# A change to a kernel

A Trainium2 kernel in Tile for eight cores. Each change is traced through the code before it is run; then its result is given, and at the end why.

## The inputs

From the reference program:

~~~python
D_MODEL = 2048
BATCH = 1
SEQ = 256
DEPTH = 1
N_META = 16
N_HEADS = 8
N_KV_HEADS = 2
HEAD_DIM = 128
ATTN_WIDTH = N_HEADS * HEAD_DIM
KV_WIDTH = N_KV_HEADS * HEAD_DIM
N_IDX_HEADS = 16
IDX_DIM = 64
TOPK_MAX = 256
CONV_WIDTH = D_MODEL // 2
CONV_K = 3
D_FF = 5632
ROPE_THETA = 500000.0
ROT_DIV = 4
Q_BLOCK = 128
EPS = 1e-6
kernel_name = "hybrid_dsa_shortconv_macaron_block"
SPLITS = [ATTN_WIDTH, KV_WIDTH, KV_WIDTH, N_IDX_HEADS * IDX_DIM, IDX_DIM, N_IDX_HEADS,
          CONV_WIDTH, CONV_WIDTH, CONV_WIDTH, D_MODEL, D_MODEL]
IN_COLS = int(sum(SPLITS))
SPLIT_POINTS = [int(v) for v in np.cumsum(SPLITS)[:-1]]
_drawn_inputs = setup_float32
def setup_float32(seed: int = 0) -> dict:
    key = jax.random.key(0)
    ks = jax.random.split(key, 20)
    f32 = jnp.float32
    def w(k, shape, fan_in):
        return jax.random.normal(k, shape, f32) * (fan_in ** -0.5)
    def gain(k, shape):
        return 1.0 + 0.02 * jax.random.normal(k, shape, f32)
    L = DEPTH
    return {
        "x": jax.random.normal(ks[0], (BATCH, SEQ, D_MODEL), f32),
        "meta_tokens": jax.random.normal(ks[1], (N_META, D_MODEL), f32),
        "ffn1_norm_g": gain(ks[2], (L, D_MODEL)),
        "ffn1_w_gate": w(ks[3], (L, D_MODEL, D_FF), D_MODEL),
        "ffn1_w_up": w(ks[4], (L, D_MODEL, D_FF), D_MODEL),
        "ffn1_w_down": w(ks[5], (L, D_FF, D_MODEL), D_FF),
        "mix_norm_g": gain(ks[6], (L, D_MODEL)),
        "w_in": w(ks[7], (L, D_MODEL, IN_COLS), D_MODEL),
        "q_norm_g": gain(ks[8], (L, HEAD_DIM)),
        "k_norm_g": gain(ks[9], (L, HEAD_DIM)),
        "conv_w": w(ks[10], (L, CONV_K, CONV_WIDTH), CONV_K),
        "conv_b": 0.01 * jax.random.normal(ks[11], (L, CONV_WIDTH), f32),
        "w_attn_branch": w(ks[12], (L, ATTN_WIDTH, D_MODEL), ATTN_WIDTH),
        "w_conv_branch": w(ks[13], (L, CONV_WIDTH, D_MODEL), CONV_WIDTH),
        "w_out": w(ks[14], (L, D_MODEL, D_MODEL), D_MODEL),
        "ffn2_norm_g": gain(ks[15], (L, D_MODEL)),
        "ffn2_w_gate": w(ks[16], (L, D_MODEL, D_FF), D_MODEL),
        "ffn2_w_up": w(ks[17], (L, D_MODEL, D_FF), D_MODEL),
        "ffn2_w_down": w(ks[18], (L, D_FF, D_MODEL), D_FF),
    }
def setup_float32(seed=0):
    import zlib
    import numpy as np
    out = dict(_drawn_inputs(seed))
    spreads = {}
    factors = {'ffn1_norm_g': 4.243,
     'q_norm_g': 84.061,
     'k_norm_g': 27.85,
     'conv_b': 48.138,
     'ffn2_norm_g': 7.819}
    for name, (base, spread) in spreads.items():
        noise = np.random.default_rng([zlib.crc32(name.encode()), seed]).standard_normal(out[name].shape)
        drawn = base * np.exp(spread * noise) if base else spread * noise
        out[name] = __import__('jax').numpy.asarray(drawn.astype(out[name].dtype))
    for name, factor in factors.items():
        out[name] = (out[name] * factor).astype(out[name].dtype)
    return out
def setup_inputs():
    return {k: jnp.asarray(v).astype(jnp.bfloat16) for k, v in setup_float32(0).items()}
~~~

## The kernel

This version passes the check below. Parts that the changes do not touch are left out, as marked.

~~~python
import ml_dtypes
import numpy as np
import concourse.bass as bass
import concourse.tile as tile
from concourse import mybir
BF = mybir.dt.bfloat16
FH = mybir.dt.float16
F32 = mybir.dt.float32
ACT = mybir.ActivationFunctionType
ALU = mybir.AluOpType
AX = mybir.AxisListType
ALLC = ("core_a", "core_b", "hbm")
T = 272
NM = 16
NT = 256
# ... lines 16 to 22 stand in the diff
        "ffn1_w_up": (None, None, ALLC),
        "ffn1_w_down": (None, ALLC, None),
        "ffn2_w_gate": (None, None, ALLC),
        "ffn2_w_up": (None, None, ALLC),
# ... lines 27 to 31 left out
        "w_attn_branch": (None, None, ALLC),
        "w_conv_branch": (None, None, ALLC),
        "w_out": (None, None, ALLC),
# ... lines 35 to 51 left out
def _tables():
# ... lines 53 to 55 left out
    sel = (p[:, None] % 32 == p[None, :] % 32).astype(np.float32)
# ... lines 57 to 61 left out
    for c in range(8):
# ... lines 63 to 70 left out
        percore.append(np.concatenate([cos, sin, rot, cm], axis=1))
        pcf.append(np.tile(np.array([[kk, 1.0 - kk, EPS * kk + (1.0 - kk), 0.0]], np.float32), (128, 1)))
    bf = np.float16
    return common.astype(bf), np.concatenate(percore, 0).astype(bf), np.concatenate(pcf, 0)
def kernel(tc: tile.TileContext, ins: dict, outs: list) -> None:
# ... lines 76 to 83 left out
    SYNC = mybir.DependencyInfo(mybir.DependencyClass.Sync, mybir.DependencyReason.DATA)
    x = ins["x"][0, :, :]
    out = outs[0][0, :, :]
    w_in = ins["w_in"][0, :, :]
    pid_sp = nc.sync.partition_id()
    pid_dve = nc.vector.partition_id()
    with (
# ... lines 91 to 110 stand in the diff
        xm = sb([16, 2048], BF, "xm", "big1")
        xa = sb([128, 2048], BF, "xa", "s4a")
        xb = sb([128, 2048], BF, "xb", "s4b")
        identb = sb([128, 128], BF, "identb")
        vr1 = sb([16, 128], BF, "vr1")
        vr = sb([10, 128], BF, "vr")
# ... lines 117 to 119 left out
        xs_m = sb([16, 256], BF, "xs_m")
        xs = sb([128, 2, 256], BF, "xs")
        g = nc.gpsimd
        nc.scalar.dma_start(out=identb[:], in_=ident_d[:, :])
        nc.scalar.dma_start(out=vr1[:], in_=ins["ffn1_norm_g"][0, :].rearrange("(k p) -> k p", p=128))
        for i in range(2):
            c = slice(i * 1024, (i + 1) * 1024)
# ... lines 127 to 130 left out
        ident = com[:, 0:128]
        sel = com[:, 128:256]
        rotA, rotI = com[:, 256:384], com[:, 384:512]
        cosA, sinA = com[:, 512:768], com[:, 768:1024]
        cosI, sinI = com[:, 1024:1280], com[:, 1280:1536]
        maskI = com[:, 1536:1540]
        cosK, sinK, rotK, cmask = pct[:, 0:272], pct[:, 272:544], pct[:, 544:672], pct[:, 672:944]
# ... lines 138 to 149 left out
        def gu_weights(f, atag):
            wg, wu = ins[f + "_w_gate"][0, :, :], ins[f + "_w_up"][0, :, :]
            wA, wB = [], []
            for i in range(4):
# ... lines 154 to 156 left out
                wA.append(t)
            if f == "ffn1":
                small_loads()
            for i in range(4):
                t = wp.tile([128, 4, 2, 448], BF, name=f"{f}B{i}", tag=f"wB{i}")
                for s, w in enumerate((wg, wu)):
                    for kk in range(2):
                        r0 = i * 512 + kk * 256
                        wdma(t[:, 2 * kk : 2 * kk + 2, s, :], w[r0 : r0 + 256, 256:704].rearrange("(k p) c -> p k c", p=128))
                wB.append(t)
            wC = ap_.tile([128, 16, 2, 64], BF, name=f"{f}C", tag="kv_all")
# ... lines 168 to 171 left out
        wd1 = []
        for j in range(6):
            n = 128 if j < 5 else 64
            t = wp.tile([n, 2048], BF, name=f"wd1_{j}", tag=f"wd{j}")
# ... lines 176 to 192 stand in the diff
        kva = (1 - hi4) * (1024 + 128 * pid_sp) + hi4 * 2560
        kvb0 = kva + (1 - hi4) * 64
        kva = nc.s_assert_within(kva, 1024, 2560)
# ... lines 196 to 220 stand in the diff
        nc.vector.memset(onesc[:], 1.0 / 2048)
        ones8 = sb([8, 128], FH, "ones8")
        nc.vector.memset(ones8[:], 1.0)
        ones128 = sb([128, 128], FH, "ones128")
        nc.vector.memset(ones128[:], 1.0 / 128)
        epsc = sb([128, 1], F32, "epsc")
        nc.vector.memset(epsc[:], EPS)
        gps = ps("gps", BF)
        nc.tensor.transpose(gps[:, 0:16], vr1[:, :], identb[0:16, 0:16])
        g1T = sb([128, 16], F32, "g1T")
        nc.vector.tensor_copy(g1T[:], gps[:, 0:16])
        xT = sb([128, 16, T], FH, "xT")
        hid = sb([128, 6, T], FH, "hid")
        pA = [ps(f"f1a{i}") for i in range(4)]
        def x_tiles(k0):
            pt = ps(f"xt{k0}", BF)
            for i in range(2):
                k = k0 + i
                o = i * T
                nc.tensor.transpose(pt[:, o : o + 16], xm[:, k * 128 : (k + 1) * 128], identb[0:16, 0:16])
                nc.tensor.transpose(pt[:, o + 16 : o + 144], xa[:, k * 128 : (k + 1) * 128], identb)
                nc.tensor.transpose(pt[:, o + 144 : o + 272], xb[:, k * 128 : (k + 1) * 128], identb)
            for i in range(2):
                k = k0 + i
                if i:
                    nc.scalar.activation(xT[:, k, :], pt[:, i * T : (i + 1) * T], ACT.Copy, scale=g1T[:, k : k + 1])
                else:
                    nc.vector.tensor_scalar(xT[:, k, :], pt[:, i * T : (i + 1) * T], g1T[:, k : k + 1], None, ALU.mult)
        def groupA(k0):
            for k in range(k0, k0 + 2):
                for s in range(2):
                    for jj in range(2):
                        mm(pA[2 * jj + s][:, 0:T], w1A[k // 4][:, k % 4, s, jj * 128 : (jj + 1) * 128], xT[:, k, :], start=k == 0, stop=k == 15)
        x_tiles(0)
        x_tiles(2)
        for k0 in range(4, 16, 2):
            x_tiles(k0)
            groupA(k0 - 4)
# ... lines 259 to 261 left out
        nc.vector.memset(ssq[:], 1.0)
        for i, (t, n) in enumerate(((xm, 16), (xa, 128), (xb, 128))):
            junk = sb([128, 2048], BF, f"junk{i}", "big0")
            nc.scalar.activation(junk[:n, :], t[:n, :], ACT.Square, accum_out=ssq[:n, i : i + 1])
        rt = sb([128, 3], F32, "rt")
        nc.scalar.activation(rt[:], ssq[:], ACT.Sqrt, bias=epsc[:], scale=1.0 / 2048)
        nc.vector.reciprocal(rt[:], rt[:])
        r1p = ps("r1p")
        for i, (n, c0) in enumerate(((16, 0), (128, 16), (128, 144))):
            dg = tmp([128, 128], F32, "dgx", "dgp")
            nc.vector.tensor_scalar(dg[:n, :n], identb[:n, :n], rt[:n, i : i + 1], None, ALU.mult)
            mm(r1p[:, c0 : c0 + n], ones_f[:n, :], dg[:n, :n], start=True, stop=True)
        r1 = sb([128, T], F32, "r1")
        nc.vector.tensor_copy(r1[:], r1p[:, 0:T])
        def swiglu(pg, pu, rg, ru, o, n, N):
            g1 = tmp([128, T], F32, "g1")
            u1 = tmp([128, T], F32, "u1")
            s1 = tmp([128, T], F32, "s1")
            nc.vector.tensor_tensor(g1[:n, :N], pg, rg, ALU.mult)
            nc.scalar.activation(s1[:n, :N], g1[:n, :N], ACT.Silu)
            nc.vector.tensor_tensor(u1[:n, :N], pu, ru, ALU.mult)
            nc.vector.tensor_tensor(o, s1[:n, :N], u1[:n, :N], ALU.mult)
        for jj in range(2):
            swiglu(pA[2 * jj][:, 0:T], pA[2 * jj + 1][:, 0:T], r1[:], r1[:], hid[:, jj, :], 128, T)
        for jj in range(2):
            pg, pu = ps(f"f1g{jj}"), ps(f"f1u{jj}")
            for s, p_ in enumerate((pg, pu)):
                for k in range(16):
                    mm(p_[:, 0:T], w1B[k // 4][:, k % 4, s, jj * 128 : (jj + 1) * 128], xT[:, k, :], start=k == 0, stop=k == 15)
            swiglu(pg[:, 0:T], pu[:, 0:T], r1[:], r1[:], hid[:, 2 + jj, :], 128, T)
        ph = ps("f1h")
        for k in range(16):
            mm(ph[:, 0:T], w1B[k // 4][:, k % 4, 0, 256:384], xT[:, k, :], start=k == 0, stop=k == 15)
        pu4 = ps("f1u4")
        for k in range(16):
            mm(pu4[:, 0:T], w1B[k // 4][:, k % 4, 1, 256:384], xT[:, k, :], start=k == 0, stop=k == 15)
        swiglu(ph[:, 0:T], pu4[:, 0:T], r1[:], r1[:], hid[:, 4, :], 128, T)
        p5 = ps("f1h5")
        for k in range(16):
            mm(p5[:, 0:T], w1C[:, k, :, :], xT[:, k, :], start=k == 0, stop=k == 15)
        swiglu(p5[0:64, 0:T], p5[64:128, 0:T], r1[0:64, :], r1[64:128, :], hid[0:64, 5, :], 64, T)
        vps = ps("vps", BF)
# ... lines 304 to 318 stand in the diff
        g.tensor_scalar(onesK[:], ones128[:], pcf[:, 0:1], None, ALU.mult)
        rotAg = sb([128, 128], FH, "rotAg")
        g.tensor_scalar(rotAg[:], rotA, vT[:, 20:21], None, ALU.mult)
        rotKg = sb([128, 128], FH, "rotKg")
        g.tensor_scalar(rotKg[:], rotK, gke[:], None, ALU.mult)
        cosAg = sb([128, NT], FH, "cosAg")
        g.tensor_scalar(cosAg[:], cosA, vT[:, 20:21], None, ALU.mult)
        cosKg = sb([128, T], FH, "cosKg")
        g.tensor_scalar(cosKg[:], cosK, gke[:], None, ALU.mult)
        rs_srcs = sb([128, 2, 8, T], FH, "rs_src", "xT")
        rs_src = [rs_srcs[:, j] for j in range(2)]
        rsr = [sb([128, 8, T], FH, f"rsr{j}", f"big{j}") for j in range(2)]
        h1all = [sb([128, 8, T], FH, f"h1all{j}") for j in range(2)]
        ss_all = sb([8, 2, T], BF, "ss_all")
        qi_in = sb([128, 8, 32], FH, "qi_in")
        q_in = sb([128, 8, 32], FH, "q_in")
        kv_all = sb([128, 8, T], FH, "kv_all")
        conv_all = sb([128, 8, NT], FH, "conv_all", "s4a")
        o_all = sb([128, 8, NT], FH, "o_all", "s4b")
# ... lines 338 to 345 stand in the diff
                r = sems.pop()
# ... lines 347 to 480 stand in the diff
                maskI.unsqueeze(1).unsqueeze(3).to_broadcast([128, 2, 4, 2]), ALU.mult,
            )
            wsel = sb([128, 2, 2], F32, "wsel")
# ... lines 484 to 512 stand in the diff
                    nc.scalar.activation(rl[:], dp[:, 0:T], ACT.Relu)
                else:
                    nc.vector.tensor_scalar(rl[:], dp[:, 0:T], 0.0, None, ALU.max)
                rls.append(rl)
            for i in range(4):
                mm(iscp[:, 0:T], selw[:, i, :], rls[i][:], start=i == 0, stop=i == 3)
            work = sb([128, T], F32, "work")
            nc.vector.scalar_tensor_tensor(work[:], cmask, BIG, iscp[:, 0:T], ALU.mult, ALU.add)
            for it in range(8):
                m8 = tmp([128, 8], F32, "m8")
                nc.vector.max(out=m8[:], in_=work[:])
# ... lines 524 to 531 stand in the diff
                nc.scalar.copy(zc[:, 0:NT], zt[nm])
                zm = tmp([128, T], F32, "zm")
                g.tensor_tensor(zm[:, 0:NT], zc[:, 0:NT], r2x, ALU.mult)
                th = sb([128, NT], FH, f"th_{nm}")
                nc.scalar.activation(th[:], zm[:, 0:NT], ACT.Tanh, scale=0.5)
# ... lines 537 to 548 stand in the diff
                    nc.tensor.transpose(vp[0:n, kt * 128 : (kt + 1) * 128], kv_all[:, 2 + gg, kt * 128 : kt * 128 + n], ident)
                nc.scalar.copy(v_[:, 0:2, :], vp[:, 0:256].rearrange("p (a b) -> p a b", a=2))
                nc.scalar.copy(v_[0:16, 2, :], vp[0:16, 256:384])
# ... lines 552 to 558 stand in the diff
                nc.scalar.copy(tv[:, 0:NT], yp[:, 0:NT])
                t1_ = tmp([128, T], F32, "tv1", "zm")
                g.tensor_scalar(t1_[:, 0:NT], gates[f"gv{m}"][:], 1.0, None, ALU.add)
                g.tensor_tensor(yc[:, m, :], t1_[:, 0:NT], tv[:, 0:NT], ALU.mult)
            o_s = sb([128, 8, 32], FH, "o_s")
            scale = float(128 ** -0.5)
            for gg in range(2):
                sm = tmp([128, T], F32, "sm")
                nc.vector.scalar_tensor_tensor(sm[:], mb[:], BIG, sps[gg][:, 0:T], ALU.mult, ALU.add)
# ... lines 568 to 570 left out
                nc.vector.tensor_scalar(nb[:], mx[:], -scale, None, ALU.mult)
                P = tmp([128, T], FH, "P")
                sme = tmp([128, 1], F32, "sme")
                nc.scalar.activation(P[:], sm[:], ACT.Exp, bias=nb[:], scale=scale, accum_out=sme[:])
                rs_ = tmp([128, 1], F32, "rs_")
# ... lines 576 to 596 stand in the diff
                nc.vector.scalar_tensor_tensor(t1_[:, 0:NT], gates[f"ga{m}"][:], 1.0, yp[:, 0:NT], ALU.add, ALU.mult)
                mg = tmp([128, NT], FH, "mg", "sq")
                nc.vector.tensor_tensor(mg[:], t1_[:, 0:NT], yc[:, m, :], ALU.add)
                send(mg_all[m][:], mg[:], repeat=AG)
        w2A, w2B, w2C = gu_weights("ffn2", "wi")
        wd2 = []
        for j in range(6):
            n = 128 if j < 5 else 64
            t = wp.tile([n, 8, 256], BF, name=f"wd2_{j}", tag=f"wd{j}")
            for h in range(2):
                wdma(t[:, 4 * h : 4 * h + 4, :], ins["ffn2_w_down"][0, :, :].rearrange("(r f) c -> f r c", r=8)[j * 128 : j * 128 + n, 4 * h : 4 * h + 4, :])
            wd2.append(t)
        h2all = [sb([128, 8, NT], FH, f"h2all{j}", f"big{j}") for j in range(2)]
        ss_all2 = sb([8, 2, T], BF, "ss_all2")
        hid2 = [wp.tile([128 if j < 5 else 64, 8, NT], FH, name=f"hid2_{j}", tag=f"wA{j}" if j < 4 else f"wi{j}") for j in range(6)]
        ot_alls = sb([128, 2, 8, NT], BF, "ot_all", "xT")
        ot_all = [ot_alls[:, t] for t in range(2)]
        so2 = [t[:] for t in (*h2all, ss_all2, *hid2)] + ot_all
        with tc.collective(replica_groups=groups, shared_outs=so2, sems=11) as cc:
            sems = list(cc.sems)
            def send(dst, src, repeat=None, rearrange=None):
# ... lines 618 to 627 stand in the diff
                        mm(wps_[m][:, 0:NT], wo[R // 4][:, (2 * R + j) % 8, m * 128 : (m + 1) * 128], mg_all[j][:, R, :], start=j == 0 and R == 0, stop=j == 1 and R == 7)
            for m in range(2):
                nc.vector.scalar_tensor_tensor(h2f[:, m, :], wps_[m][:, 0:NT], 0.5, h1f[:, m, 16:T], ALU.mult, ALU.add)
                hg = tmp([128, NT], FH, "hg")
                nc.scalar.activation(hg[:], h2f[:, m, :], ACT.Copy, scale=vT[:, 18 + m : 19 + m])
                send(h2all[m][:], hg[:], repeat=AG)
                sq = tmp([128, NT], BF, "sq")
                nc.scalar.activation(sq[:], h2f[:, m, :], ACT.Square)
                mm(ssp2[0:1, 0:NT], onesc[:], sq[:], start=m == 0, stop=m == 1)
                g.tensor_copy(h2b[:, m, :], h2f[:, m, :])
            ss = tmp([1, 2, T], BF, "ss")
# ... lines 639 to 645 stand in the diff
                    k = 2 * R + piece
                    rhs = h2all[piece][:, R, :]
                    st = piece == 0 and R == 0
                    en = piece == 1 and R == 7
# ... lines 650 to 653 left out
                    else:
                        mm(bank[:, 0:NT], w2C[:, k, :, :], rhs, start=st, stop=en)
                        continue
                    mm(bank[:, 0:NT], wt[:, 0, :], rhs, start=st, stop=en, skip_group_check=True)
# ... lines 658 to 664 stand in the diff
            nc.scalar.activation(r3[:], mps[:, 0:NT], ACT.Sqrt, bias=epsc[:])
            nc.vector.reciprocal(r3[:], r3[:])
            for jt in range(6):
                gu2(jt, 1)
                b = banks[jt]
                n = 128 if jt < 5 else 64
                hs = tmp([128, NT], FH, "hs", "hg")
                if jt < 5:
                    swiglu(b[:, 0:NT], b[:, NT : 2 * NT], r3[:], r3[:], hs[:], 128, NT)
                else:
                    swiglu(b[0:64, 0:NT], b[64:128, 0:NT], r3[0:64, :], r3[64:128, :], hs[0:64, :], 64, NT)
                send(hid2[jt][:], hs[0:n, :], repeat=AG)
# ... lines 677 to 683 stand in the diff
                for jt in range(6):
                    n = 128 if jt < 5 else 64
                    for R in range(8):
                        mm(po[:, 0:NT], hid2[jt][0:n, R, ts_], wd2[jt][0:n, R, :], start=False, stop=jt == 5 and R == 7, skip_group_check=True)
                os_ = tmp([128, NT], BF, "os_", "hg")
                nc.scalar.activation(os_[:], po[:, 0:NT], ACT.Copy, scale=0.5)
                send(ot_all[tt], os_[:], repeat=AG)
                nc.sync.dma_start(out=out[ts_, :].rearrange("p (r c) -> p r c", r=8), in_=ot_all[tt])
~~~

## The check

Each version is built for the chip and then run in the instruction-level simulator with its race detector on. The run must end, and the outputs must be finite and agree with the reference within bounds. A version can fail by a data race, a semaphore race, a deadlock, NaN or inf, wrong values, a read of memory that it has not written, or a refusal by the build. The simulator fills memory that was never written with NaN and refuses most reads of bytes that still belong to an earlier tile. Tile gives a tile its slot at its first write; tiles of one tag take their slots in the order in which the code first writes them, while other ready work may be reordered; a deadlock over slots is found when the kernel is built.

## Change 1, to the kernel above

~~~diff
--- before.py
+++ after.py
@@ -16,7 +16,6 @@
 EPS = 1e-6
 BIG = -1e30
 REP = -3e38
-INFLIGHT = 3
 def input_shard_spec():
     return {
         "ffn1_w_gate": (None, None, ALLC),
@@ -91,20 +90,27 @@
         tc.tile_pool(name="wts", bufs=1) as wp,
         tc.tile_pool(name="act", bufs=1) as ap_,
         tc.tile_pool(name="tmp", bufs=2) as tp,
-        tc.psum_pool(name="psum", bufs=8) as pp,
+        tc.psum_pool(name="psum", bufs=1) as pp,
     ):
         def sb(shape, dt, name, tag=None):
             return ap_.tile(shape, dt, name=name, tag=tag or name)
         def tmp(shape, dt, name, tag=None, bufs=None):
             kw = {} if bufs is None else {"bufs": bufs}
             return tp.tile(shape, dt, name=name, tag=tag or name, **kw)
-        def ps(name, dt=F32):
-            return pp.tile([128, 512 if dt == F32 else 1024], dt, name=name, tag="ps")
+        rr = [0]
+        def ps(name, dt=F32, bank=None):
+            if bank is None:
+                bank = rr[0] % 8
+                rr[0] += 1
+            return pp.tile([128, 512 if dt == F32 else 1024], dt, name=name, tag=f"b{bank}")
         hist = []
-        def wdma(o, i):
+        window = [6]
+        def wdma(o, i, after=None):
             d = nc.sync.dma_start(out=o, in_=i)
-            if len(hist) >= INFLIGHT:
-                tc.add_manual_dep(d.ins, hist[-INFLIGHT].ins.name, SYNC, reason="weight stream window")
+            if len(hist) >= window[0]:
+                tc.add_manual_dep(d.ins, hist[-window[0]].ins.name, SYNC, reason="weight stream window")
+            if after is not None:
+                tc.add_manual_dep(d.ins, after.ins.name, SYNC, reason="weight stream gate")
             hist.append(d)
             return d
         mm = nc.tensor.matmul
@@ -176,17 +182,16 @@
             for c in range(0, 2048, 1024):
                 wdma(t[:, c : c + 1024], ins["ffn1_w_down"][0, j * 128 : j * 128 + n, c : c + 1024])
             wd1.append(t)
-        def win_tile(name, lo, width, tag):
+        def win_tile(name, lo, width, tag, after=None):
             n = 16 * 128 // width
             ts = []
             for i in range(0, 16, n):
                 t = wp.tile([128, n, width], BF, name=f"{name}{i}", tag=tag[len(ts)])
                 for h in range(0, n, n // 2):
                     r0 = (i + h) * 128
-                    wdma(t[:, h : h + n // 2, :], w_in[r0 : r0 + n * 64, bass.ds(lo, width)].rearrange("(k p) c -> p k c", p=128))
+                    wdma(t[:, h : h + n // 2, :], w_in[r0 : r0 + n * 64, bass.ds(lo, width)].rearrange("(k p) c -> p k c", p=128), after)
                 ts.append(t)
             return lambda k, c0: ts[k // n][:, k % n, c0 : c0 + 128]
-        w_qi = win_tile("w_qi", 1536 + pid_sp * 128, 128, ["wi0"])
         w_kvt = wp.tile([128, 16, 128], BF, name="w_kv", tag="wi1")
         w_kv = lambda k, c0: w_kvt[:, k, :]
         hi4 = pid_sp >> 2
@@ -196,25 +201,11 @@
         kvb = nc.s_assert_within(kvb0, 1024, 2560)
         for s, lo in enumerate((kva, kvb)):
             wdma(w_kvt[:, :, s * 64 : (s + 1) * 64], w_in[:, bass.ds(lo, 64)].rearrange("(k p) c -> p k c", p=128))
+        w_qi = win_tile("w_qi", 1536 + pid_sp * 128, 128, ["wi0"])
         w_wi = wp.tile([128, 16, 16], BF, name="w_wi")
         wdma(w_wi[:], w_in[:, 2624:2640].rearrange("(k p) c -> p k c", p=128))
         w_q = win_tile("w_q", pid_sp * 128, 128, ["wi2"])
         w_xc = win_tile("w_xc", 2640 + pid_sp * 128, 128, ["wi3"])
-        w_gc = win_tile("w_gc", 4688 + pid_sp * 128, 128, ["wi4"])
-        w_gb = win_tile("w_gb", 3664 + pid_sp * 128, 128, ["wi5"])
-        w_ga = win_tile("w_ga", 5712 + pid_sp * 256, 256, ["wA0", "wA1"])
-        w_gv = win_tile("w_gv", 7760 + pid_sp * 256, 256, ["wA2", "wA3"])
-        wcb = wp.tile([128, 8, 256], BF, name="wcb", tag="wd0")
-        for h in range(2):
-            wdma(wcb[:, 4 * h : 4 * h + 4, :], ins["w_conv_branch"][0, h * 512 : h * 512 + 512, :].rearrange("(k p) c -> p k c", p=128))
-        wab = wp.tile([128, 8, 256], BF, name="wab", tag="wd1")
-        for h in range(2):
-            wdma(wab[:, 4 * h : 4 * h + 4, :], ins["w_attn_branch"][0, h * 512 : h * 512 + 512, :].rearrange("(k p) c -> p k c", p=128))
-        wo = [wp.tile([128, 8, 256], BF, name=f"wo{i}", tag=f"wd{2 + i}") for i in range(2)]
-        for i in range(2):
-            for h in range(2):
-                r0 = i * 1024 + h * 512
-                wdma(wo[i][:, 4 * h : 4 * h + 4, :], ins["w_out"][0, r0 : r0 + 512, :].rearrange("(k p) c -> p k c", p=128))
         ones_f = sb([128, 128], F32, "ones_f")
         nc.vector.memset(ones_f[:], 1.0)
         onesc = sb([128, 1], BF, "onesc")
@@ -304,15 +295,6 @@
         nc.tensor.transpose(vps[:, 0:10], vr[:, :], identb[0:10, 0:10])
         vT = sb([128, 26], F32, "vT")
         nc.vector.tensor_copy(vT[:, 16:26], vps[:, 0:10])
-        xsT = sb([128, 2, T], F32, "xsT")
-        xsp = ps("xsp", BF)
-        for m in range(2):
-            o = m * T
-            c = slice(m * 128, (m + 1) * 128)
-            nc.tensor.transpose(xsp[:, o : o + 16], xs_m[:, c], identb[0:16, 0:16])
-            nc.tensor.transpose(xsp[:, o + 16 : o + 144], xs[:, 0, c], identb)
-            nc.tensor.transpose(xsp[:, o + 144 : o + 272], xs[:, 1, c], identb)
-        nc.scalar.copy(xsT[:].rearrange("p a t -> p (a t)"), xsp[:, 0 : 2 * T])
         gke = sb([128, 1], F32, "gke")
         g.tensor_scalar(gke[:], vT[:, 21:22], pcf[:, 0:1], pcf[:, 1:2], ALU.mult, ALU.add)
         onesK = sb([128, 128], FH, "onesK")
@@ -338,8 +320,6 @@
         mg_all = [sb([128, 8, NT], FH, f"mg_all{j}") for j in range(2)]
         h1f = sb([128, 2, T], F32, "h1f")
         so = [rsr[0][:], rsr[1][:], h1all[0][:], h1all[1][:], ss_all[:], qi_in[:], q_in[:], kv_all[:], conv_all[:], o_all[:], mg_all[0][:], mg_all[1][:]]
-        def finish_norm(cc, sems, N, hf, g_off, h_all, ss_dst, sspos, col0, name):
-            pass
         with tc.collective(replica_groups=groups, shared_outs=so, sems=12) as cc:
             sems = list(cc.sems)
             def send(dst, src, repeat=None, rearrange=None):
@@ -347,134 +327,167 @@
                 inc = cc.remote_dma_broadcast_einops(dst, src, remote_sem=r, repeat=repeat, rearrange=rearrange)
                 cc.wait_inc(r, inc, acquire=[dst])
             AG, A2A = "R p f -> S p R f", "R p S f -> S p R f"
-            ssp = None
-            for j in range(2):
-                for S in range(8):
-                    m = 2 * S + j
-                    pd = ps(f"pd{m}")
-                    for kt in range(6):
-                        n = 128 if kt < 5 else 64
-                        mm(pd[:, 0:T], wd1[kt][:, m * 128 : (m + 1) * 128], hid[0:n, kt, :], start=kt == 0, stop=kt == 5)
-                    if S % 2:
-                        nc.scalar.activation(rs_src[j][:, S, :], pd[:, 0:T], ACT.Copy, scale=0.5)
-                    else:
-                        nc.vector.tensor_scalar(rs_src[j][:, S, :], pd[:, 0:T], 0.5, None, ALU.mult)
-                send(rsr[j][:], rs_src[j], rearrange=A2A)
-            ssp = ps("ssp")
-            for j in range(2):
-                a4 = sb([128, 4, T], F32, f"a4_{j}", "a4")
-                nc.vector.tensor_tensor(a4[:], rsr[j][:, 0:4, :], rsr[j][:, 4:8, :], ALU.add)
-                nc.vector.tensor_tensor(a4[:, 0:2, :], a4[:, 0:2, :], a4[:, 2:4, :], ALU.add)
-                nc.vector.tensor_tensor(a4[:, 0, :], a4[:, 0, :], a4[:, 1, :], ALU.add)
-                nc.vector.tensor_tensor(h1f[:, j, :], a4[:, 0, :], xsT[:, j, :], ALU.add)
+            def down(j, S):
+                m = 2 * S + j
+                pd = ps(f"pd{m}", bank=(8 * j + S) % 5)
+                for kt in range(6):
+                    n = 128 if kt < 5 else 64
+                    mm(pd[:, 0:T], wd1[kt][:, m * 128 : (m + 1) * 128], hid[0:n, kt, :], start=kt == 0, stop=kt == 5)
+                if S % 2 or j:
+                    nc.scalar.activation(rs_src[j][:, S, :], pd[:, 0:T], ACT.Copy, scale=0.5)
+                else:
+                    nc.vector.tensor_scalar(rs_src[j][:, S, :], pd[:, 0:T], 0.5, None, ALU.mult)
+            ssp = ps("ssp", bank=5)
+            sqs, red_first = [], []
+            def reduce_h1(j):
+                red = ps(f"red{j}", bank=6 + j)
+                c = slice(j * 128, (j + 1) * 128)
+                mm(red[:, 0:16], xs_m[:, c], identb[0:16, 0:16], start=True, stop=False, skip_group_check=True)
+                for a in range(2):
+                    mm(red[:, 16 + 128 * a : 144 + 128 * a], xs[:, a, c], identb[:], start=False, stop=False, skip_group_check=True)
+                for r in range(8):
+                    f = mm(red[:, 0:T], ident, rsr[j][:, r, :], start=False, stop=r == 7, skip_group_check=True)
+                    if r == 0:
+                        red_first.append(f)
                 hg = tmp([128, T], FH, "hg")
-                nc.scalar.activation(hg[:], h1f[:, j, :], ACT.Copy, scale=vT[:, 16 + j : 17 + j])
+                nc.scalar.activation(hg[:], red[:, 0:T], ACT.Copy, scale=vT[:, 16 + j : 17 + j])
                 send(h1all[j][:], hg[:], repeat=AG)
                 sq = tmp([128, T], BF, "sq")
-                nc.scalar.activation(sq[:], h1f[:, j, :], ACT.Square)
-                mm(ssp[0:1, 0:T], onesc[:], sq[:], start=j == 0, stop=j == 1)
+                nc.scalar.activation(sq[:], red[:, 0:T], ACT.Square)
+                nc.vector.tensor_copy(h1f[:, j, :], red[:, 0:T])
+                sqs.append(sq)
+            for S in range(8):
+                down(0, S)
+            send(rsr[0][:], rs_src[0], rearrange=A2A)
+            for S in range(5):
+                down(1, S)
+            reduce_h1(0)
+            for S in range(5, 8):
+                down(1, S)
+            send(rsr[1][:], rs_src[1], rearrange=A2A)
+            zt = {}
+            plan = {}
+            def zbank(bank, *items):
+                first = True
+                for name, N, t0, w, c0 in items:
+                    o = 0 if first else 256
+                    plan[name] = (bank, o, N, t0, w, c0, first)
+                    zt[name] = bank[:, o : o + N]
+                    first = False
+            def project(name, js):
+                bank, o, N, t0, w, c0, first = plan[name]
+                for j in js:
+                    for R in range(8):
+                        f = mm(
+                            bank[:, o : o + N], w(2 * R + j, c0), h1all[j][:, R, t0 : t0 + N],
+                            start=first and j == 0 and R == 0, stop=j == 1 and R == 7, skip_group_check=True,
+                        )
+                return f
+            zbank(ps("z_kv", bank=1), ("kv", T, 0, w_kv, 0))
+            zbank(ps("z_qiq", bank=0), ("qi", NT, 16, w_qi, 0), ("q", NT, 16, w_q, 0))
+            zbank(ps("z_xc", bank=2), ("xc", 258, 14, w_xc, 0))
+            for nm in ("kv", "qi", "q", "xc"):
+                project(nm, (0,))
+            reduce_h1(1)
+            for j in range(2):
+                mm(ssp[0:1, 0:T], onesc[:], sqs[j][:], start=j == 0, stop=j == 1)
             ss = tmp([1, 2, T], BF, "ss")
             nc.vector.tensor_copy(ss[:, 0, :], ssp[0:1, 0:T])
             nc.vector.tensor_tensor(ss[:, 1, :], ssp[0:1, 0:T], ss[:, 0, :], ALU.subtract)
             send(ss_all[:], ss[:], repeat="R p a f -> S (R p) a f")
-            zt = {}
-            bank_a, bank_kv = ps("z_qiq"), ps("z_kv")
-            bank_xc, bank_gc = ps("z_xc"), ps("z_gc")
-            bank_b, bank_c, bank_d = ps("z_gbga"), ps("z_gagv"), ps("z_gv")
-            plan = [
-                ("qi", bank_a, 0, NT, 16, w_qi, 0, True),
-                ("kv", bank_kv, 0, T, 0, w_kv, 0, True),
-                ("q", bank_a, 256, NT, 16, w_q, 0, False),
-                ("xc", bank_xc, 0, 258, 14, w_xc, 0, True),
-                ("gc", bank_gc, 0, 258, 14, w_gc, 0, True),
-                ("gb", bank_b, 0, NT, 16, w_gb, 0, True),
-                ("ga0", bank_b, 256, NT, 16, w_ga, 0, False),
-                ("ga1", bank_c, 0, NT, 16, w_ga, 128, True),
-                ("gv0", bank_c, 256, NT, 16, w_gv, 0, False),
-                ("gv1", bank_d, 0, NT, 16, w_gv, 128, True),
-            ]
-            for name, bank, o, N, t0, w, c0, first in plan:
-                zt[name] = bank[:, o : o + N]
-            def project(name, j):
-                for nm, bank, o, N, t0, w, c0, first in plan:
-                    if nm != name:
-                        continue
-                    for R in range(8):
-                        mm(
-                            bank[:, o : o + N], w(2 * R + j, c0), h1all[j][:, R, t0 : t0 + N],
-                            start=first and j == 0 and R == 0, stop=j == 1 and R == 7, skip_group_check=True,
-                        )
-            for p_ in plan:
-                project(p_[0], 0)
-            mps = ps("mps")
+            after = red_first[0]
+            w_gc = win_tile("w_gc", 4688 + pid_sp * 128, 128, ["wi4"], after)
+            zbank(ps("z_gc", bank=3), ("gc", 258, 14, w_gc, 0))
+            h1owns = sb([128, 2, 8, 4, 32], FH, "h1own", "a4")
+            h1own = [h1owns[:, j] for j in range(2)]
+            def own_rows(j):
+                src = h1all[j][:, :, bass.ds(pid_dve * 32 + 16, 32)]
+                for rep in range(4):
+                    nc.vector.tensor_copy(h1own[j][:, :, rep, :], src)
+            own_rows(0)
+            project("gc", (0,))
+            kv1 = project("kv", (1,))
+            after = kv1
+            window[0] = 3
+            w_gb = win_tile("w_gb", 3664 + pid_sp * 128, 128, ["wi5"], after)
+            w_ga = win_tile("w_ga", 5712 + pid_sp * 256, 256, ["wA0", "wA1"])
+            w_gv = win_tile("w_gv", 7760 + pid_sp * 256, 256, ["wA2", "wA3"])
+            wcb = wp.tile([128, 8, 256], BF, name="wcb", tag="wd0")
+            for h in range(2):
+                wdma(wcb[:, 4 * h : 4 * h + 4, :], ins["w_conv_branch"][0, h * 512 : h * 512 + 512, :].rearrange("(k p) c -> p k c", p=128))
+            wab = wp.tile([128, 8, 256], BF, name="wab", tag="wd1")
+            for h in range(2):
+                wdma(wab[:, 4 * h : 4 * h + 4, :], ins["w_attn_branch"][0, h * 512 : h * 512 + 512, :].rearrange("(k p) c -> p k c", p=128))
+            wo = [wp.tile([128, 8, 256], BF, name=f"wo{i}", tag=f"wd{2 + i}") for i in range(2)]
+            for i in range(2):
+                for h in range(2):
+                    r0 = i * 1024 + h * 512
+                    wdma(wo[i][:, 4 * h : 4 * h + 4, :], ins["w_out"][0, r0 : r0 + 512, :].rearrange("(k p) c -> p k c", p=128))
+            zbank(ps("z_gbga", bank=4), ("gb", NT, 16, w_gb, 0), ("ga0", NT, 16, w_ga, 0))
+            project("qi", (1,))
+            mps = ps("mps", bank=5)
             for a in range(2):
                 mm(mps[:, 0:T], ones8[:], ss_all[:, a, :], start=a == 0, stop=a == 1)
             r2 = sb([128, T], F32, "r2")
             nc.scalar.activation(r2[:], mps[:, 0:T], ACT.Sqrt, bias=epsc[:])
             nc.vector.reciprocal(r2[:], r2[:])
             r2x = r2[:, 16:T]
-            h1owns = sb([128, 2, 8, 4, 32], FH, "h1own", "a4")
-            h1own = [h1owns[:, j] for j in range(2)]
-            for j in range(2):
-                src = h1all[j][:, :, bass.ds(pid_dve * 32 + 16, 32)]
-                for rep in range(4):
-                    nc.vector.tensor_copy(h1own[j][:, :, rep, :], src)
-            project("qi", 1)
-            project("kv", 1)
-            project("q", 1)
-            wps = ps("wps")
-            for j in range(2):
-                for R in range(8):
-                    mm(wps[:, 0:16], h1own[j][:, R, :, :], w_wi[:, 2 * R + j, :], start=j == 0 and R == 0, stop=j == 1 and R == 7)
+            project("q", (1,))
+            Zk = sb([128, T], FH, "Zk")
+            nc.vector.tensor_tensor(Zk[:], zt["kv"], r2[:], ALU.mult)
             Zi = sb([128, NT], FH, "Zi")
             nc.vector.tensor_tensor(Zi[:], zt["qi"], r2x, ALU.mult)
-            Zk = sb([128, T], FH, "Zk")
-            nc.vector.tensor_tensor(Zk[:], zt["kv"], r2[:], ALU.mult)
             Zq = sb([128, NT], FH, "Zq")
             nc.vector.tensor_tensor(Zq[:], zt["q"], r2x, ALU.mult)
             sqk = sb([128, T], BF, "sqk")
             nc.scalar.activation(sqk[:], Zk[:], ACT.Square)
             sqq = sb([128, NT], BF, "sqq")
             nc.scalar.activation(sqq[:], Zq[:], ACT.Square)
-            project("xc", 1)
-            rp = ps("rp_i")
+            t1k = tmp([128, T], F32, "rt1", "g1")
+            g.tensor_tensor(t1k[:], Zk[:], cosKg[:], ALU.mult)
+            t1i = tmp([128, T], F32, "rt1", "g1")
+            g.tensor_tensor(t1i[:, :NT], Zi[:], cosI, ALU.mult)
+            project("xc", (1,))
+            rp2 = ps("rp_k", bank=6)
+            mm(rp2[:, 0:T], rotKg[:], Zk[:], start=True, stop=True)
+            rp = ps("rp_i", bank=7)
             mm(rp[:, 0:NT], rotI, Zi[:], start=True, stop=True)
-            t1 = tmp([128, T], F32, "rt1", "g1")
-            t2 = tmp([128, T], F32, "rt2", "u1")
-            nc.gpsimd.tensor_tensor(t1[:, :NT], Zi[:], cosI, ALU.mult)
-            nc.vector.tensor_tensor(t2[:, :NT], rp[:, 0:NT], sinI, ALU.mult)
-            qi_s = sb([128, 8, 32], FH, "qi_s")
-            nc.vector.tensor_tensor(qi_s[:].rearrange("p a b -> p (a b)"), t1[:, :NT], t2[:, :NT], ALU.add)
-            send(qi_in[:], qi_s[:], rearrange=A2A)
-            rp2, rp3 = ps("rp_k"), ps("rp_k2")
-            mm(rp2[:, 0:T], rotKg[:], Zk[:], start=True, stop=True)
+            rp3 = ps("rp_k2", bank=5)
             mm(rp3[:, 0:T], onesK[:], sqk[:], start=True, stop=True)
             rk = tmp([128, T], F32, "rk", "s1")
             nc.scalar.activation(rk[:], rp3[:, 0:T], ACT.Sqrt, bias=pcf[:, 2:3])
+            t2 = tmp([128, T], F32, "rt2", "u1")
+            nc.vector.tensor_tensor(t2[:, :NT], rp[:, 0:NT], sinI, ALU.mult)
+            qi_s = sb([128, 8, 32], FH, "qi_s")
+            nc.vector.tensor_tensor(qi_s[:].rearrange("p a b -> p (a b)"), t1i[:, :NT], t2[:, :NT], ALU.add)
+            send(qi_in[:], qi_s[:], rearrange=A2A)
+            t2 = tmp([128, T], F32, "rt2", "u1")
+            nc.vector.tensor_tensor(t2[:], rp2[:, 0:T], sinK, ALU.mult)
             nc.vector.reciprocal(rk[:], rk[:])
-            t1 = tmp([128, T], F32, "rt1", "g1")
+            nc.vector.tensor_tensor(t1k[:], t1k[:], t2[:], ALU.add)
+            kv_s = sb([128, T], FH, "kv_s")
+            nc.vector.tensor_tensor(kv_s[:], t1k[:], rk[:], ALU.mult)
+            send(kv_all[:], kv_s[:], repeat=AG)
+            t1q = tmp([128, T], F32, "rt1", "g1")
+            g.tensor_tensor(t1q[:, :NT], Zq[:], cosAg[:], ALU.mult)
+            project("gc", (1,))
+            rpq = ps("rp_q", bank=7)
+            mm(rpq[:, 0:NT], rotAg[:], Zq[:], start=True, stop=True, skip_group_check=True)
+            mm(rpq[:, NT : 2 * NT], ones128[:], sqq[:], start=False, stop=True, skip_group_check=True)
+            rq = tmp([128, T], F32, "rk", "s1")
+            nc.scalar.activation(rq[:, :NT], rpq[:, NT : 2 * NT], ACT.Sqrt, bias=epsc[:])
             t2 = tmp([128, T], F32, "rt2", "u1")
-            nc.gpsimd.tensor_tensor(t1[:], Zk[:], cosKg[:], ALU.mult)
-            nc.vector.tensor_tensor(t2[:], rp2[:, 0:T], sinK, ALU.mult)
-            nc.vector.tensor_tensor(t1[:], t1[:], t2[:], ALU.add)
-            kv_s = sb([128, T], FH, "kv_s")
-            nc.vector.tensor_tensor(kv_s[:], t1[:], rk[:], ALU.mult)
-            send(kv_all[:], kv_s[:], repeat=AG)
-            project("gc", 1)
-            rp4, rp5 = ps("rp_q"), ps("rp_q2")
-            mm(rp4[:, 0:NT], rotAg[:], Zq[:], start=True, stop=True)
-            mm(rp5[:, 0:NT], ones128[:], sqq[:], start=True, stop=True)
-            rq = tmp([128, T], F32, "rk", "s1")
-            nc.scalar.activation(rq[:, :NT], rp5[:, 0:NT], ACT.Sqrt, bias=epsc[:])
+            nc.vector.tensor_tensor(t2[:, :NT], rpq[:, 0:NT], sinA, ALU.mult)
             nc.vector.reciprocal(rq[:, :NT], rq[:, :NT])
-            t1 = tmp([128, T], F32, "rt1", "g1")
-            t2 = tmp([128, T], F32, "rt2", "u1")
-            nc.gpsimd.tensor_tensor(t1[:, :NT], Zq[:], cosAg[:], ALU.mult)
-            nc.vector.tensor_tensor(t2[:, :NT], rp4[:, 0:NT], sinA, ALU.mult)
-            nc.vector.tensor_tensor(t1[:, :NT], t1[:, :NT], t2[:, :NT], ALU.add)
+            nc.vector.tensor_tensor(t1q[:, :NT], t1q[:, :NT], t2[:, :NT], ALU.add)
             q_s = sb([128, 8, 32], FH, "q_s")
-            nc.vector.tensor_tensor(q_s[:].rearrange("p a b -> p (a b)"), t1[:, :NT], rq[:, :NT], ALU.mult)
+            nc.vector.tensor_tensor(q_s[:].rearrange("p a b -> p (a b)"), t1q[:, :NT], rq[:, :NT], ALU.mult)
             send(q_in[:], q_s[:], rearrange=A2A)
+            own_rows(1)
+            wps = ps("wps", bank=6)
+            for j in range(2):
+                for R in range(8):
+                    mm(wps[:, 0:16], h1own[j][:, R, :, :].rearrange("p a b -> p (a b)"), w_wi[:, 2 * R + j, :], start=j == 0 and R == 0, stop=j == 1 and R == 7)
             w_sb = sb([128, 2, 4, 2], F32, "w_sb")
             nc.vector.tensor_tensor(
                 w_sb[:], wps[:, 0:16].rearrange("p (g i q) -> p g i q", g=2, i=4),
@@ -484,29 +497,27 @@
             nc.vector.tensor_reduce(wsel[:], w_sb[:].rearrange("p g i q -> p g q i"), AX.X, ALU.add)
             selw = sb([128, 4, 128], FH, "selw")
             for i in range(4):
-                g.tensor_scalar(selw[:, i, :], sel, wsel[:, i // 2, i % 2 : i % 2 + 1], None, ALU.mult)
-            project("gb", 1)
+                nc.vector.tensor_scalar(selw[:, i, :], sel, wsel[:, i // 2, i % 2 : i % 2 + 1], None, ALU.mult)
+            project("gb", (0, 1))
             ca = tmp([128, T], F32, "ca", "g1")
             nc.vector.tensor_tensor(ca[:, 0:258], zt["xc"], r2[:, 14:T], ALU.mult)
             nc.vector.tensor_tensor(ca[:, 0:258], zt["gc"], ca[:, 0:258], ALU.mult)
             cp = tmp([128, T], F32, "cp", "u1")
-            g.tensor_tensor(cp[:, 0:258], ca[:, 0:258], r2[:, 14:T], ALU.mult)
+            nc.vector.tensor_tensor(cp[:, 0:258], ca[:, 0:258], r2[:, 14:T], ALU.mult)
+            cg = tmp([128, T], F32, "cg", "zm")
+            nc.vector.tensor_tensor(cg[:, 0:NT], zt["gb"], r2x, ALU.mult)
             cy = tmp([128, T], F32, "cy", "s1")
             g.tensor_scalar(cy[:, 0:NT], cp[:, 2:258], vT[:, 24:25], vT[:, 25:26], ALU.mult, ALU.add)
             nc.vector.scalar_tensor_tensor(cy[:, 0:NT], cp[:, 1:257], vT[:, 23:24], cy[:, 0:NT], ALU.mult, ALU.add)
             nc.vector.scalar_tensor_tensor(cy[:, 0:NT], cp[:, 0:256], vT[:, 22:23], cy[:, 0:NT], ALU.mult, ALU.add)
-            cg = tmp([128, T], F32, "cg", "g1")
-            nc.vector.tensor_tensor(cg[:, 0:NT], zt["gb"], r2x, ALU.mult)
             conv_s = sb([128, NT], FH, "conv_s")
             g.tensor_tensor(conv_s[:], cy[:, 0:NT], cg[:, 0:NT], ALU.mult)
             send(conv_all[:], conv_s[:], repeat=AG)
-            project("ga0", 1)
-            project("ga1", 1)
-            iscp = ps("iscp")
+            iscp = ps("iscp", bank=3)
             rls = []
             for i in range(4):
                 gg, qq = i // 2, i % 2
-                dp = ps(f"dots{i}")
+                dp = ps(f"dots{i}", bank=(5, 6, 7, 2)[i])
                 mm(dp[:, 0:T], qi_in[64 * qq : 64 * qq + 64, 4 * gg : 4 * gg + 4, :], kv_all[64 * qq : 64 * qq + 64, 4, :], start=True, stop=True)
                 rl = sb([128, T], FH, f"rl{i}")
                 if i % 2:
@@ -524,8 +535,10 @@
                 nc.vector.match_replace(out=work[:], in_to_replace=m8[:], in_values=work[:], imm_value=REP)
             mb = sb([128, T], F32, "mb")
             nc.vector.scalar_tensor_tensor(mb[:], work[:], -2e38, cmask, ALU.is_gt, ALU.max)
-            project("gv0", 1)
-            project("gv1", 1)
+            zbank(ps("z_gagv", bank=1), ("ga1", NT, 16, w_ga, 128), ("gv0", NT, 16, w_gv, 0))
+            zbank(ps("z_gv", bank=0), ("gv1", NT, 16, w_gv, 128))
+            for nm in ("ga0", "ga1", "gv0", "gv1"):
+                project(nm, (0, 1))
             gates = {}
             for nm in ("ga0", "ga1", "gv0", "gv1"):
                 zc = tmp([128, T], F32, "zc")
@@ -537,12 +550,12 @@
                 gates[nm] = th
             sps = []
             for gg in range(2):
-                sp_ = ps(f"sc{gg}")
+                sp_ = ps(f"sc{gg}", bank=5 + gg)
                 mm(sp_[:, 0:T], q_in[:, 4 * gg : 4 * gg + 4, :], kv_all[:, gg, :], start=True, stop=True)
                 sps.append(sp_)
             vsb = []
             for gg in range(2):
-                vp = ps(f"vp{gg}", FH)
+                vp = ps(f"vp{gg}", FH, bank=(7, 2)[gg])
                 v_ = sb([128, 3, 128], FH, f"vsb{gg}")
                 for kt in range(3):
                     n = 128 if kt < 2 else 16
@@ -552,7 +565,7 @@
                 vsb.append(v_)
             yc = sb([128, 2, NT], F32, "yc")
             for m in range(2):
-                yp = ps(f"yc{m}")
+                yp = ps(f"yc{m}", bank=(3, 2)[m])
                 for h in range(8):
                     mm(yp[:, 0:NT], wcb[:, h, m * 128 : (m + 1) * 128], conv_all[:, h, :], start=h == 0, stop=h == 7)
                 tv = tmp([128, T], F32, "tv", "zc")
@@ -576,21 +589,21 @@
                 nc.vector.reciprocal(rs_[:], sme[:])
                 dg = tmp([128, 128], FH, "dgp")
                 nc.vector.tensor_scalar(dg[:], ident, rs_[:], None, ALU.mult)
-                tp_ = ps(f"ptp{gg}")
+                tp_ = ps(f"ptp{gg}", bank=(7, 0)[gg])
                 PT = tmp([128, 3, 128], FH, "PT")
                 for kt in range(3):
                     n = 128 if kt < 2 else 16
                     mm(tp_[0:n, kt * 128 : (kt + 1) * 128], P[:, kt * 128 : kt * 128 + n], dg[:], start=True, stop=True)
                 nc.scalar.copy(PT[:, 0:2, :], tp_[:, 0:256].rearrange("p (a b) -> p a b", a=2))
                 nc.vector.tensor_copy(PT[0:16, 2, :], tp_[0:16, 256:384])
-                op = ps(f"op{gg}")
+                op = ps(f"op{gg}", bank=(1, 4)[gg])
                 for kt in range(3):
                     n = 128 if kt < 2 else 16
                     mm(op[:, 0:128], vsb[gg][0:n, kt, :], PT[0:n, kt, :], start=kt == 0, stop=kt == 2)
                 nc.scalar.copy(o_s[:, 4 * gg : 4 * gg + 4, :].rearrange("p a b -> p (a b)"), op[:, 0:128])
             send(o_all[:], o_s[:].rearrange("p a b -> p (a b)"), repeat=AG)
             for m in range(2):
-                yp = ps(f"ya{m}")
+                yp = ps(f"ya{m}", bank=(5, 6)[m])
                 for h in range(8):
                     mm(yp[:, 0:NT], wab[:, h, m * 128 : (m + 1) * 128], o_all[:, :, h * 32 : (h + 1) * 32], start=h == 0, stop=h == 7)
                 t1_ = tmp([128, T], F32, "mt", "zc")
@@ -618,10 +631,10 @@
                 r = sems.pop()
                 inc = cc.remote_dma_broadcast_einops(dst, src, remote_sem=r, repeat=repeat, rearrange=rearrange)
                 cc.wait_inc(r, inc, acquire=[dst])
-            wps_ = [ps(f"wo{m}") for m in range(2)]
+            wps_ = [ps(f"wo{m}", bank=6 + m) for m in range(2)]
             h2f = sb([128, 2, NT], F32, "h2f")
             h2b = sb([128, 2, NT], FH, "h2b")
-            ssp2 = ps("ssp2")
+            ssp2 = ps("ssp2", bank=5)
             for j in range(2):
                 for m in range(2):
                     for R in range(8):
@@ -639,7 +652,7 @@
             nc.vector.tensor_copy(ss[:, 0, 0:NT], ssp2[0:1, 0:NT])
             nc.vector.tensor_tensor(ss[:, 1, 0:NT], ssp2[0:1, 0:NT], ss[:, 0, 0:NT], ALU.subtract)
             send(ss_all2[:, :, 0:NT], ss[:, :, 0:NT], repeat="R p a f -> S (R p) a f")
-            banks = [ps(f"f2_{j}") for j in range(6)]
+            banks = [ps(f"f2_{j}", bank=j) for j in range(6)]
             def gu2(jt, piece):
                 bank = banks[jt]
                 for R in range(8):
@@ -658,7 +671,7 @@
                     mm(bank[:, NT : 2 * NT], wt[:, 1, :], rhs, start=False, stop=en, skip_group_check=True)
             for jt in range(6):
                 gu2(jt, 0)
-            mps = ps("mps2")
+            mps = ps("mps2", bank=6)
             for a in range(2):
                 mm(mps[:, 0:NT], ones8[:], ss_all2[:, a, 0:NT], start=a == 0, stop=a == 1)
             r3 = sb([128, NT], F32, "r3")
@@ -677,7 +690,7 @@
             id2 = sb([128, 128], FH, "id2")
             nc.vector.tensor_scalar(id2[:], ident, 2.0, None, ALU.mult)
             for tt in range(2):
-                po = ps(f"po{tt}")
+                po = ps(f"po{tt}", bank=7 - tt)
                 ts_ = slice(tt * 128, (tt + 1) * 128)
                 for m in range(2):
                     mm(po[:, m * 128 : (m + 1) * 128], h2b[:, m, ts_], id2[:], start=m == 0, stop=False, skip_group_check=True)
~~~

### Trace

1. Hunks, in order.
 - `INFLIGHT` removed.
 - PSUM pool goes from `bufs=8` with the single tag `"ps"` to `bufs=1` with tags `b0`..`b7`. An unnamed bank comes from `rr[0] % 8`. `wdma` gains `window[0]` (6) and `after`.
 - `win_tile` gains `after`. `w_qi` moves behind `w_kv`. The loads of `w_gc`, `w_gb`, `w_ga`, `w_gv`, `wcb`, `wab` and `wo` move later.
 - `xsT`/`xsp` removed.
 - `finish_norm` (a `pass`) removed.
 - Collective body: `down` (banks 0-4), `reduce_h1` (banks 6, 7, summing on TensorE), `ssp` on 5, `zbank`/`project` restructured, `own_rows`, rotary section on banks 5-7.
 - `selw`, `cp` move to VectorE; `cg` takes tag `zm`; dots, `iscp`, `sc`, `vp`, `yc`, `ptp`, `op`, `ya` get banks.
 - Second collective: banks 5-7 for `wo`/`ssp2`, 0-5 for `f2_`, 6 for `mps2`, 7 and 6 for `po`.

2. The pool change reaches every `ps` call, including calls in printed code that the diff does not touch. Old rule: eight slots under one tag, and a new tile takes whichever slot is free. New rule: one slot per tag, so a tile waits for the one earlier tile of its own bank. Are there hidden edits between `onesc` and `vps`? The second `win_tile` hunk ends at old line 220 = new line 211, an offset of -9, and the next hunk is `-304 +295`, again -9. So the first-FFN code stands as printed.

3. The round-robin numbers, from the first printed call. `gps = ps("gps", BF)` is `b0`. `pA = [ps(f"f1a{i}") for i in range(4)]` is `b1`, `b2`, `b3`, `b4`. Then each `x_tiles(k0)` runs `pt = ps(f"xt{k0}", BF)` once: `xt0` is `b5`, `xt2` is `b6`, `xt4` is `b7`, `xt6` is `b0`, `xt8` is `b1`, `xt10` is `b2`, `xt12` is `b3`, `xt14` is `b4`. If an unprinted earlier call shifted the count, all of these shift alike: eight `xt` tiles in a row visit all eight banks, the four of `pA` among them.

4. Question: when `xt8` wants `b1`, is `pA[0]` finished? The loop is `x_tiles(k0)` and then `groupA(k0 - 4)`.
 - k0=4: `xt4` is written in `b7`; `groupA(0)` writes `pA[0]`..`pA[3]` with `start=k == 0`. These are the first writes, so `b1`..`b4` are taken.
 - k0=6: `xt6` needs `b0`; `gps` was read by the copy into `g1T`, so the slot comes free. `groupA(2)` accumulates.
 - k0=8: `nc.tensor.transpose(pt[:, o : o + 16], ...)` of `xt8` is the first write under `b1` after `f1a0`. It must wait for the release of `pA[0]`.

5. What releases `pA[0]`? All of its accessors: the accumulations for k=0..15 (`stop=k == 15`) and the reader `swiglu(pA[2 * jj][:, 0:T], ...)`, which stands after the loop and after `r1`. The accumulation at k=8 reads `xT[:, 8, :]`, which is written only by `nc.vector.tensor_scalar(xT[:, k, :], pt[...], ...)` from `xt8`. So `xt8` waits for `pA[0]`, which waits for the matmul at k=8, which waits for `xT` slice 8, which waits for `xt8`. The chain is a cycle.

6. Can reordering break it? Tiles of a tag are first written in code order: `f1a0` comes before `xt8` under `b1`, since `groupA(0)` is traced in trip k0=4 and `xt8` in trip k0=8. Moving other ready work does not change which tile holds `b1`. Lines 259 to 261 are left out and come after the loop; nothing there can give `xT[:, 8, :]` another source that the earlier-traced `groupA` reads would wait on. Under the old pool, live tiles at this point were four `pA` plus a few `xt`, which fits eight free-choice slots; this explains why the earlier version ran. The cycle stands in the changed version.

7. Remaining places. `reduce_h1`: the `start=True` matmul into columns 0:16 clears the bank's bits, and the identity matmuls with `start=False` on columns 16:144 and 144:272 overwrite; then eight adds of `rsr[j]`. The Trainium skill's PSUM page says a flagged first matmul clears a whole bank's written-bits on the 32-partition quadrants it writes (here all four) and a later unflagged one overwrites where the bit is clear, so the sum is right. Operand dtypes are bf16 with bf16 and fp16 with fp16.

8. `rpq`: the second matmul, with `start=False` into columns 256:512 of `b7`, meets bits that the first cleared, and overwrites. The `zbank` pairs follow the same pattern: only the first item starts, at `j == 0 and R == 0`; `q` at offset 256 follows `qi`. In `z_gbga`, `gb` runs in full before `ga0`, and both stay in bank 4 until read.

9. Banks in the collective: `down(1, 0)` takes bank 8 % 5 = 3, behind `pd` of S=3, which is evacuated. `ssp` on 5 is read into `ss` before `mps` takes it. `red1` on 7 is read before `rp_i`. `wps` on 6 follows `rp_k`, which `t2` reads. `dots3` on 2 follows `z_xc`, read by `ca`. These waits point backward in code order and close.

10. `GpSimd` operands: `t1k`, `t1i`, `t1q` read SBUF only; `cg`, which reads `zt["gb"]` in PSUM, is on VectorE. `h1owns` under tag `a4` has no earlier live tile now. Names `w_gb`, `w_ga`, `w_gv` are bound before `zbank` uses them. `gate` edges: `kv1` is traced before the loads it holds back, and it depends on `w_kv` and `h1all[1]`, not on those loads. No second fault shows here.

11. Forecast: the slot cycle between `f1a0` and `xt8` under tag `b1` (with like cycles at `b2`..`b4`) lies on every schedule and is met while the kernel is built, before any value is computed. A deadlock is expected.

Verdict before the run: it deadlocks (chance of passing: 3 in 100).

### Result

The version deadlocked.

~~~text
concourse.bass_interp.DeadlockException: Deadlock detected!
Tile xt8_366 (needed by I-367, InstMatmult from kernel.py::231) is waiting for a slot of tag 'b1' of pool 'psum' (bufs=1); all of that tag's slots are held by f1a0_310.
Tile xt12_400 (needed by I-401, InstMatmult from kernel.py::231) is waiting for a slot of tag 'b3' of pool 'psum' (bufs=1); all of that tag's slots are held by f1a2_312.
Tile xt10_383 (needed by I-384, InstMatmult from kernel.py::231) is waiting for a slot of tag 'b2' of pool 'psum' (bufs=1); all of that tag's slots are held by f1a1_311.
Tile xt14_417 (needed by I-418, InstMatmult from kernel.py::231) is waiting for a slot of tag 'b4' of pool 'psum' (bufs=1); all of that tag's slots are held by f1a3_313.
Tile red0_774 (needed by I-775, InstMatmult from kernel.py::345) is waiting for a slot of tag 'b6' of pool 'psum' (bufs=1); all of that tag's slots are held by f1g0_487.
Tile red1_854 (needed by I-855, InstMatmult from kernel.py::345) is waiting for a slot of tag 'b7' of pool 'psum' (bufs=1); all of that tag's slots are held by f1u0_488.
Tile rsr1_652 (needed by I-665, InstRemoteDMABroadcastHostgenTriggerAnt from kernel.py::323) is waiting for a slot of tag 'big1' of pool 'act' (bufs=1); all of that tag's slots are held by xm_110.
Tile kv_all_658 (needed by I-665, InstRemoteDMABroadcastHostgenTriggerAnt from kernel.py::323) is waiting for a slot of tag 'kv_all' (without tag= or offset=, a tile's tag is its name) of pool 'act' (bufs=1); all of that tag's slots are held by ffn1C_171.
Tile conv_all_659 (needed by I-665, InstRemoteDMABroadcastHostgenTriggerAnt from kernel.py::323) is waiting for a slot of tag 's4a' of pool 'act' (bufs=1); all of that tag's slots are held by xa_111.
Tile o_all_660 (needed by I-665, InstRemoteDMABroadcastHostgenTriggerAnt from kernel.py::323) is waiting for a slot of tag 's4b' of pool 'act' (bufs=1); all of that tag's slots are held by xb_112.
[cut]
~~~

## Trying a fix

Step 5 found this cycle. The message shows `xt8`, `xt10`, `xt12`, `xt14` waiting on `b1`, `b2`, `b3`, `b4`, held by `f1a0`, `f1a1`, `f1a2`, `f1a3`. The transposes need banks outside `pA`: 5, 6, 7, 0. The message is cut.

~~~diff
--- before.py
+++ after.py
@@ -225,5 +225,5 @@
         pA = [ps(f"f1a{i}") for i in range(4)]
         def x_tiles(k0):
-            pt = ps(f"xt{k0}", BF)
+            pt = ps(f"xt{k0}", BF, bank=(5, 6, 7, 0)[k0 // 2 % 4])
             for i in range(2):
                 k = k0 + i
~~~

Each later `xt` tile waits only for an `xt` tile whose readers are two copies into `xT`, so `pA` can finish. Eight fewer draws leave the count equal modulo 8: `r1p` stays on `b5`, `f1g0` on `b6`, `f1u0` on `b7`. The explicit banks after that wait backward in code order. The remaining risk is a data or semaphore fault in the reordered collective that the build error hid. Chance of passing: 85 in 100.

The patched version passed the check.

The run confirms that banks 5, 6, 7 and 0 for the `xt` tiles end the deadlock, and that the reordered collective held no second fault for the check; the patched version was not run on a chip. The patch cures the fault. It gives up the `xt` tiles' turns on `b1` to `b4`, so these tiles now share four banks and `xt8` waits for `xt0`. The printed code shows no other place to mend.

## Why change 1 failed

Three rules decide the case: one slot per tag, which the code and the message both show as `bufs=1`, Tile's rule that tiles of one tag take their slots in the order in which the code first writes them, and Tile's rule that a slot is freed only after its tile's last accessor. Before the change the first-FFN lines were protected by one tag `"ps"` with eight slots, where a new tile took any free one and not the bank of an accumulator still waiting for its data.

On a chip. The build stops while the instructions are being ordered, so no program exists and nothing reaches a chip.

The trace in hindsight. No step stopped the right forecast; steps 3 to 5 decided it. Two remarks rested on left-out lines: the printed loop takes `groupA` only to k=11, so "k=0..15" in step 5 and the claim about lines 259 to 261 in step 6 are inference, but the k=8 matmul is printed and suffices. Step 3's doubt about an earlier unprinted `ps` call is settled: the tags in the message match its count. Steps 7 to 10 named no second fault, and the patched version, which leaves the lines they discuss as they were, passed the check.

To carry over. When a shared pool of slots becomes one slot per tag, list each tile's tag through the loops and check that no tile lands on the slot of an earlier tile whose remaining accesses depend, directly or through other instructions, on the new tile.
